# A change to a kernel

A Trainium2 kernel in Tile. Each change is traced through the code before it is run; then its result is given, and at the end why.

## The inputs

From the reference program:

~~~python
D_MODEL = 1024
BATCH = 1
SEQ = 512
DEPTH = 2
HEAD_DIM = 128
N_MEM_TOK = 256
MEM_HEADS = 4
MEM_W = MEM_HEADS * HEAD_DIM
A_GROUPS = ((128, 1), (512, 4), (2048, 16))
N_A_GROUPS = len(A_GROUPS)
A_HEADS = 8
A_W = A_HEADS * HEAD_DIM
B_Q_HEADS = 8
B_KV_HEADS = 2
B_GROUP = B_Q_HEADS // B_KV_HEADS
B_W = B_Q_HEADS * HEAD_DIM
B_KV_W = B_KV_HEADS * HEAD_DIM
MIX_W = A_W
BRANCH_W = MIX_W + MEM_W
IN_A = 3 * N_A_GROUPS * A_W + MEM_W + BRANCH_W
IN_B = B_W + 2 * B_KV_W + MEM_W + BRANCH_W
ROPE_THETA = 500000.0
ROT_DIM_A = HEAD_DIM // 4
AXIAL_THETA = 10000.0
GRID_W = 64
Q_BLOCK = 128
EPS = 1e-6
N_A = (DEPTH + 1) // 2
N_B = DEPTH // 2
kernel_name = 'hybrid_dilated_axial_gqa_encoder'
_drawn_inputs = setup_inputs
def setup_inputs(seed: int = 0) -> dict:
    key = jax.random.key(seed)
    ks = jax.random.split(key, 16)
    nrm = jax.random.normal
    f32 = jnp.float32
    return {
        'x': nrm(ks[0], (BATCH, SEQ, D_MODEL), f32),
        'mem': nrm(ks[1], (BATCH, N_MEM_TOK, D_MODEL), f32),
        'norm_g': 1.0 + 0.01 * nrm(ks[2], (DEPTH, D_MODEL), f32),
        'mem_norm_g': 1.0 + 0.01 * nrm(ks[3], (DEPTH, D_MODEL), f32),
        'w_mem_kv': nrm(ks[4], (DEPTH, D_MODEL, 2 * MEM_W), f32) * D_MODEL ** -0.5,
        'mem_qn_g': 1.0 + 0.01 * nrm(ks[5], (DEPTH, HEAD_DIM), f32),
        'mem_kn_g': 1.0 + 0.01 * nrm(ks[6], (DEPTH, HEAD_DIM), f32),
        'w_out': nrm(ks[7], (DEPTH, BRANCH_W, D_MODEL), f32) * BRANCH_W ** -0.5,
        'w_in_a': nrm(ks[8], (N_A, D_MODEL, IN_A), f32) * D_MODEL ** -0.5,
        'qn_a': 1.0 + 0.01 * nrm(ks[9], (N_A, N_A_GROUPS, HEAD_DIM), f32),
        'kn_a': 1.0 + 0.01 * nrm(ks[10], (N_A, N_A_GROUPS, HEAD_DIM), f32),
        'w_in_b': nrm(ks[11], (N_B, D_MODEL, IN_B), f32) * D_MODEL ** -0.5,
        'qn_b': 1.0 + 0.01 * nrm(ks[12], (N_B, HEAD_DIM), f32),
        'kn_b': 1.0 + 0.01 * nrm(ks[13], (N_B, HEAD_DIM), f32),
    }
def setup_inputs(seed=0):
    import zlib
    import numpy as np
    out = dict(_drawn_inputs(seed))
    spreads = {}
    factors = {'norm_g': 8.0,
     'mem_norm_g': 8.0,
     'mem_qn_g': 8.0,
     'mem_kn_g': 8.0,
     'qn_a': 8.0,
     'kn_a': 8.0,
     'qn_b': 8.0,
     'kn_b': 8.0}
    for name, (base, spread) in spreads.items():
        noise = np.random.default_rng([zlib.crc32(name.encode()), seed]).standard_normal(out[name].shape)
        drawn = base * np.exp(spread * noise) if base else spread * noise
        out[name] = __import__('jax').numpy.asarray(drawn.astype(out[name].dtype))
    for name, factor in factors.items():
        out[name] = (out[name] * factor).astype(out[name].dtype)
    return out
~~~

## The kernel

This version passes the check below. Parts that the changes do not touch are left out, as marked.

~~~python
import math
from contextlib import ExitStack
import numpy as np
import concourse.bass as bass
import concourse.tile as tile
from concourse import mybir
from concourse._compat import with_exitstack
F32 = mybir.dt.float32
F32R = mybir.dt.float32r
AF = mybir.ActivationFunctionType
ALU = mybir.AluOpType
AX = mybir.AxisListType
PSUM = bass.MemoryType.PSUM
DRAM = bass.MemoryType.DRAM
D, S, NM = 1024, 512, 256
EPS = 1e-6
QS = 128 ** -0.5
TCKW = {}
NBIG, NM4, NS2, SCRATCH = 7, 23, 14, 2048
RING, LEAD = 4, 2
BULK, ACTIVE, SET_AT, MEM_B, PREP_Y, PREP_B, HALF, SET_B = 2, 2, 15, 14, 1, 1, {"a": 3, "b": 3, "o": 0}, 12
MEM_STEP = 1, 1
MEM_D = 4
PAUSE = 2
DIRECT, DIRECT_B = (7,), (3, 4, 5, 6, 7)
LO_K, TURN_K, HI_V, LO_V = (4, 4), (8, 6), (1, 6), (9, 2)
PD = 2
EO = 2, 2, 1, 2, 2, 1
# ... lines 29 to 38 stand in the diff
class Driver:
    def __init__(self):
        self.slot = 0
        self.urgent = []
        self.bulk = []
        self.after = []
        self.first = []
        self.banks = []
    def release(self, gen, delay):
        self.banks.append([self.slot + delay, gen])
    def free(self):
        due = [t for t in self.banks if t[0] <= self.slot + 1]
        self.banks = [t for t in self.banks if t[0] > self.slot + 1]
        for _, gen in due:
            try:
                self.urgent.append([self.slot + 1 + max(1, next(gen)), gen])
            except StopIteration:
                pass
    def spawn(self, gen, delay=0):
        self.urgent.append([self.slot + delay, gen])
    def later(self, gen, delay=0):
        self.bulk.append([self.slot + delay, gen])
    def late(self, f):
        self.after.append(f)
    def soon(self, f):
        self.first.append(f)
    def _begin(self):
        first, self.first = self.first, []
        for f in first:
            f()
    def _step(self, q, t):
        try:
            t[0] = self.slot + max(1, next(t[1]))
        except StopIteration:
            q.remove(t)
    def tick(self, bulk=None):
        self.slot += 1
        self._begin()
        for t in list(self.urgent):
            if t[0] <= self.slot:
                self._step(self.urgent, t)
        n = bulk or BULK
        for t in self.bulk[:ACTIVE]:
            if n and t[0] <= self.slot:
                self._step(self.bulk, t)
                n -= 1
        for f in self.after:
            f()
        self.after = []
    def half(self):
        self._begin()
# ... lines 90 to 92 left out
        for f in self.after:
            f()
        self.after = []
# ... lines 96 to 100 left out
def trunk_kernel(ctx: ExitStack, tc: tile.TileContext, x, mem, wall, norm_g, mem_norm_g, gcol,
                 qn_a, kn_a, qn_b, kn_b, ident_d, mask_d, tab_a, tab_b, out):
    nc = tc.nc
    V, A, G, T = nc.vector, nc.scalar, nc.gpsimd, nc.tensor
    pool = ctx.enter_context(tc.tile_pool(name="pool", bufs=1))
    small = ctx.enter_context(tc.tile_pool(name="small", bufs=8))
    psum = ctx.enter_context(tc.tile_pool(name="psum", bufs=4, space=PSUM))
    dram = ctx.enter_context(tc.tile_pool(name="dram", bufs=4, space=DRAM))
    ctx.enter_context(tc.manual_schedule())
    drv = Driver()
# ... lines 111 to 122 left out
    def split(hi, lo, src, act=True):
        if act:
            A.copy(hi, src)
        else:
            V.tensor_copy(hi, src)
        V.tensor_tensor(lo, src, hi.bitcast(F32), ALU.subtract)
# ... lines 129 to 137 left out
    ORDER = ("21", "11", "T1", "T2", "22", "T3", "T4")
    LOADS = (("21", "21"), ("11", "11"), ("T1", "12"), ("T2", "22"), ("22", "22"), ("T3", "12"))
    GROUPS = {"T2": (2, 2), "T2b": (2, 2), "O1": (1, 4)}
    def pieces(kind):
        return 2 * GROUPS[kind][0] if kind in GROUPS else 4 if kind in ("W1", "W1b", "W1bs", "W1o") else 8
    class Weights:
        def __init__(self):
            self.items, self.last, self.need, self.allocs, self.sums = [], [], [], [], []
            self.users, self.kinds = {}, []
            g = 0
            for c in SEQ:
                kind, d = PLAN[c], sum(pieces(k) for k in PLAN[:c])
                base = len(self.items)
                if kind in GROUPS:
                    units, nb = GROUPS[kind]
                    if kind == "O1":
                        n = PLAN[c - 1] == "O1"
                        for x in range(2):
                            self.items.append((c, "P", x))
                            self.last.append(g + 5)
# ... lines 158 to 162 left out
                    for u in range(units):
                        for x in (2 * u, 2 * u + 1):
                            self.items.append((c, "P", x))
                            self.last.append(g + (u + 1) * nb - 1)
# ... lines 167 to 171 left out
                else:
                    n = 1 if kind in ("W1", "W1b", "W1bs", "W1o") else 2
                    at = {k: [d + i * n + x for x in range(n)] for i, k in enumerate(("11", "21", "12", "22") if kind == "W1o" else ("21", "11", "12", "22"))}
                    if kind == "W2c":
                        at = {k: [(d + 4 * (k[1] == "1") + o, w, x) for x in range(n)] for k, o, w in (("21", 0, 3), ("11", 1, 1), ("12", 1, 1), ("22", 0, 3))}
                    self.allocs += [((c, k, x), at[q][x], kind) for k, q in LOADS for x in range(n)]
                    for k in ORDER[:5] + ("T4", "T3") if kind == "W1o" else ORDER:
                        for x in range(n):
                            self.items.append((c, k, x))
                            self.last.append(g)
# ... lines 182 to 184 left out
                            if k != "T4":
                                self.users[c, k, x] = 1 if k in ("22", "T3") or k == "11" and c >= T1_DMA else 2
                            g += 1
                self.kinds += [kind] * (g - len(self.kinds))
            assert sum(pieces(k) for k in PLAN) == wall.shape[0]
# ... lines 190 to 218 left out
        def sum(self, force=False, want=None):
            for n, (key, d) in enumerate(self.sums[:8]):
# ... lines 221 to 225 left out
                if k == "T1" and c >= T1_DMA:
                    if not self.ripe(self.load_at, key, force):
                        continue
                    self.load(G, self.tile[key], d, accum_op=ALU.add)
                elif k == "T1":
                    if not (self.ripe(self.load_at, key, force, 4 if c in KEEP_C else None) and self.ripe(self.at, (c, "11", x), force)):
                        continue
                    V.tensor_tensor(self.tile[key], self.tile[key], self.tile[c, "11", x], ALU.add)
                    self.use((c, "11", x))
                elif k == "T2":
                    if not (self.ripe(self.load_at, key, force) and self.ripe(self.at, (c, "T1", x), force, 1 if c < T1_DMA else None)):
                        continue
                    G.dma_start(self.tile[key], self.tile[c, "T1", x], accum_op=ALU.add)
                    self.use((c, "T1", x))
                elif k == "T3":
                    if not self.ripe(self.load_at, key, force):
                        continue
                    self.load(G, self.tile[key], d, accum_op=ALU.add)
                else:
                    if not (self.ripe(self.lo_at, (c, "21", x), force, 1) and self.ripe(self.at, (c, "T2", x), force, T4_AT.get(c))):
                        continue
                    self.tile[key] = self.tile[c, "21", x]
                    G.dma_start(self.tile[key], self.tile[c, "T2", x], accum_op=ALU.add)
                    self.use((c, "T2", x))
# ... lines 250 to 253 left out
        def hi(self, force=False):
            i = self.n_hi
            if i >= len(self.items) or not self.ripe(self.at, self.items[i], force, 1 if self.items[i][1] == "T1" and self.items[i][0] < T1_DMA else None):
                return False
            if i >= RING and self.last[i - RING] > self.g - (not force and self.items[i - RING][1] != "P"):
# ... lines 259 to 262 left out
            A.copy(wh, self.tile[self.items[i]])
# ... lines 264 to 266 left out
        def lo(self):
# ... lines 268 to 271 left out
            V.tensor_tensor(wo, self.tile[key], wh.bitcast(F32), ALU.subtract)
# ... lines 273 to 284 left out
        def advance(self):
            self.g += 1
            for _ in range(1 if self.kinds[self.g] == "W1bs" else 2):
# ... lines 288 to 296 left out
            assert self.n_lo > self.taken, (self.g, self.taken)
            self.taken += 1
            return self.op[self.taken - 1]
    W = Weights()
    def chunk(units, nb, group, evac):
        ps = [None] * nb
        for u in range(units):
            w = []
            for h, l in (W.take(), W.take()):
                w += [(h[:, k * 512:(k + 1) * 512], l[:, k * 512:(k + 1) * 512]) for k in range(2)]
            for b in range(nb):
                if u == 0:
                    ps[b] = pj()
                group(w, u, b, ps[b])
                drv.free()
                if u == units - 1:
                    drv.release(evac(b, ps[b]), 2)
                W.advance()
                drv.tick()
    n_half = [0]
    PRODUCTS = (("12", 0, True), ("11", 1, True), ("S1", 0, True), ("S2", 1, False), ("S4", 0, False), ("S3", 1, False), ("22", 0, True))
    def s_chunk(n, act, ev, tokens=True, pre=None, half=False, soon=False, tight=False, place=None, pairs=False, K=4, tail=None):
        units, per = n // 256, 1024 // n
        bank, snap = [None, None, None], {}
        def keep(name, u, b):
            t = snap[name, u] = place({"z": "11", "s5": "22", "s2": "12", "s3": "21"}[name], u) if place else s2(name="sn")
            A.copy(t, b)
            yield 1
            if name in ("z", "s5") and tail:
                tail[0](name, u, t)
            if name == "s3":
                diff(u)
                yield 1
                yield from ev("22", u, snap["s5", u])
        def diff(u):
            if (u, "22") not in snap:
                c = snap[u, "22"] = snap["s5", u]
                V.tensor_tensor(c, c, snap["s3", u], ALU.subtract)
        def add(q, name, u, b):
            t = snap[name, u]
            if name == "s3":
                diff(u)
            if tail and q == "11":
                yield from tail[3](u, t, b)
                return
            V.tensor_tensor(t, b, t, ALU.subtract if q == "12" else ALU.add)
            if not tail:
                yield 1
            yield from ev(q, u, t)
        after = ((keep, "z"), (add, "11", "z"), (keep, "s5"), (keep, "s2"), (add, "12", "s2"), (keep, "s3"), (add, "21", "s3"))
        def mid(u, b):
# ... lines 348 to 355 stand in the diff
            if fresh:
                bank[s] = [(at if s == 2 else pj)() for _ in range(units)]
            for x in range(K // per):
                wh, wo = [t.rearrange("p (c k e) -> p k c e", c=2, e=256) if pairs else t.rearrange("p (k c) -> p k c", c=n) for t in W.take()]
                ah, al = act[a][:, 0], act[a][:, 1]
                def regions():
                    for b in range(2):
# ... lines 363 to 369 stand in the diff
                            mm_early(o, ah[:, k, ts], wh[:, k, c], al[:, k, ts], wh[:, k, c], False)
                        for k in range(per):
                            mm_late(o, ah[:, k, ts], wo[:, k, c], k == per - 1)
                        while ("21", 1) not in snap:
                            drv.free()
                            drv.tick()
                        tail[2](b, snap["21", b], snap["s5", b], o, c)
                    continue
                for b, k, kk, bs, o in regions():
                    if half and b and k == per // 2:
                        n_half[0] += 1
                        if n_half[0] % half == 0:
                            drv.half()
                    st = fresh and kk == 0 and (units == 2 or b == 0)
                    if tokens:
                        mm_early(o, ah[:, kk, bs], wh[:, k], al[:, kk, bs], wh[:, k], st)
                    else:
                        mm_early(o, wh[:, k, bs], ah[:, kk], wh[:, k, bs], al[:, kk], st)
                for b, k, kk, bs, o in regions():
                    if tokens:
                        mm_late(o, ah[:, kk, bs], wo[:, k], kk == K - 1)
                    else:
                        mm_late(o, wo[:, k, bs], ah[:, kk], kk == K - 1)
                drv.free()
                W.advance()
                if x == K // per - 1:
                    f, *arg = after[i]
                    for u in range(units):
                        d = 2 if f is keep or tight and i == 1 else 2 + u + (units == 1 and i == 6 and not soon)
                        drv.release(f(*arg, u, bank[s][u]), d)
                drv.tick()
    def rstd_of(ss, n):
        r = sm(n, "rstd")
        e = sm(n, "mse")
        G.tensor_scalar(e, ss, EPS, None, ALU.add)
        G.tensor_tensor(r, e, half[:, 0:n], ALU.pow)
        return r
    ident = pool.tile([128, 128], F32, name="ident")
    gc = pool.tile([128, 10], F32, name="gc")
    gk = pool.tile([128, 3], F32, name="gk")
    tabs = pool.tile([128, 2048], F32, tag="tabs", name="tabs", bufs=1)
    mask = tabs[:, 0:512]
    ropeA = tabs[:, 512:2048].rearrange("p (c b s e) -> p c b s e", c=2, b=4, s=6)
    half = pool.tile([128, 8], F32, name="half")
    rm = pool.tile([128, 6], F32, name="rm")
    ones = tabs[0:1, 0:128]
    V.memset(half, -0.5)
    V.memset(ones, 1.0)
    A.activation(small.tile([128, 1], F32, tag="sm1", name="warm"), half[:, 0:1], AF.Exp)
    class Act:
        def __init__(self, n):
# ... lines 421 to 426 left out
    def norm_1(xb, both=False):
        ss = sm(2, "ss")
        for j in range(2):
            jk = s2(name="sq")
            if both and j:
                V.tensor_tensor_reduce(jk, xb[j], xb[j], 1.0 / 1024.0, 0.0, ALU.mult, ALU.add, ss[:, j:j + 1])
            else:
                A.activation(jk, xb[j], AF.Square, scale=1.0 / 32.0, accum_out=ss[:, j:j + 1])
        r, e = sm(1, "rstd"), sm(1, "mse")
        G.tensor_tensor(e, ss[:, 0:1], ss[:, 1:2], ALU.add)
# ... lines 437 to 440 left out
    def turn4(src, hi, lo, mid=None):
        p = at("xT")
        for k in range(4):
            T.transpose(p[:, k * 128:(k + 1) * 128], src[:, k * 128:(k + 1) * 128], ident)
        p = p.rearrange("p (k t) -> p k t", k=4)
        if mid:
            mid()
# ... lines 448 to 456 left out
    def proj_t(act, sels, evac, mid=None):
        def group(w, u, b, p):
# ... lines 459 to 461 left out
            if mid:
                mid(u, b)
# ... lines 464 to 466 left out
        chunk(2, len(sels), group, evac)
# ... lines 468 to 479 left out
    def first_t(H, top, c):
        ps = [(k, turn4(top[j], *slot(H, k, c))) for k, j in (("12", 1), ("11", 0))]
        for k, p in ps:
            A.copy(whole(k, c), p)
    def diffs_t(H, low, c):
        f22 = whole("22", c)
        A.copy(f22, turn4(low[1], None, None))
# ... lines 487 to 489 left out
        V.tensor_tensor(s1, p, f22, ALU.subtract)
        V.tensor_tensor(s3, full["11", c], p, ALU.subtract)
        split(*slot(H, "S1", c), s1)
    def rest_t(H, c, ds, spread=False):
        def put(k, f):
            hi, lo = slot(H, k, c)
            A.copy(hi, f)
            (drv.soon if spread and c and k == "S2" else drv.late)(lambda: V.tensor_tensor(lo, f, hi.bitcast(F32), ALU.subtract))
        s1, s2_, s4, s3, f22 = [full.pop((k, c)) for k in ("S1", "11", "12", "S3", "22")]
        V.tensor_tensor(s2_, s1, s2_, ALU.subtract)
        if not spread:
            V.tensor_tensor(s4, s4, s2_, ALU.add)
        put("S2", s2_)
        if spread:
            yield ds[0] - 1
            V.tensor_tensor(s4, s4, s2_, ALU.add)
# ... lines 506 to 514 left out
    def head_sq(p, n=4, by=QS):
        ss = sm(n, "hss")
        for j in range(n):
            jk = small.tile([128, 128], F32, tag="junk", name="junk", bufs=2)
            A.activation(jk, p[:, j * 128:(j + 1) * 128], AF.Square, scale=by, accum_out=ss[:, j:j + 1])
# ... lines 520 to 534 left out
    def row_load(name, src):
        t = m4(name="row")
        nc.sync.dma_start(t, src.to_broadcast([128, D]))
# ... lines 538 to 555 left out
    def put_norm(q, gain, hi, lo, wait=0):
        drv.late(lambda: A.activation(hi, q, AF.Copy, scale=gain))
        if wait:
            yield wait
        drv.soon(lambda: V.scalar_tensor_tensor(lo, q, gain, hi.bitcast(F32), ALU.mult, ALU.subtract))
        yield 1
    def mem_kv(layer, M, mid=None):
# ... lines 563 to 565 left out
        def ev_k(b, p):
            r = head_sq(p) if layer else head_sq(p, by=rm[:, 2 + b:3 + b])
            def rest():
# ... lines 569 to 574 left out
                yield from put_norm(q, gk_m[layer], kt_[0][:, :, cs], kt_[1][:, :, cs], LO_K[layer])
            drv.release(rest(), 2)
            yield 1
        def ev_v(b, p):
            t = s2(name="vr") if layer else raw[:, b * 512:b * 512 + 512]
            A.activation(t, p, AF.Copy, scale=0.5 if layer else rm[:, 4 + b:5 + b])
            yield HI_V[layer]
            A.copy(vt_[0][:, b], t)
            yield LO_V[layer]
            V.tensor_tensor(vt_[1][:, b], t, vt_[0][:, b].bitcast(F32), ALU.subtract)
            yield 1
        proj_t(M, NAT[:2], ev_k, mid)
        proj_t(M, NAT[:2], ev_v)
        return kt_, vt_
    def pipeline(n, *stages, ready=None, step=1):
        last = max(k for k, _, _ in stages)
        for t in range(n + last):
            while ready and t < n and not ready(t):
                yield 1
            for k, f, late in stages:
                if 0 <= t - k < n:
                    if late:
                        drv.late(lambda f=f, i=t - k: f(i))
# ... lines 598 to 600 left out
    def mem_attn(qm, km, vm, put, step):
# ... lines 602 to 611 left out
        def exps(i):
            nm, den, rd, pp = pr[i]
            sp = sc.pop(i)
            for j in range(2):
                A.activation(pp[:, j], sp[:, j], AF.Exp, bias=nm[:, j:j + 1], accum_out=den[:, j:j + 1])
        def recip(i):
            V.reciprocal(pr[i][2], pr[i][1])
        def scale(i):
            _, _, rd, pp = pr[i]
            for j in range(2):
                A.activation(pp[:, j], pp[:, j], AF.Copy, scale=rd[:, j:j + 1])
# ... lines 623 to 630 left out
        def hi(i):
            A.copy(pts[i][0], tp[i])
        def lo(i):
            V.tensor_tensor(pts[i][1], tp.pop(i), pts[i][0].bitcast(F32), ALU.subtract)
# ... lines 635 to 644 left out
        def out_(i):
            h, b2 = divmod(i, 2)
            if b2:
                os = put(h)
                A.copy(os, oo.pop(h))
                put(h, os)
        yield from pipeline(8, (0, score, 0), (1, exps, 0), (6, pv, 0), (4, turn, 0), (2, scale, 0),
                            (0, top, 1), (1, recip, 1), (4, hi, 1), (4, lo, 1), (6, out_, 1), step=step)
    def out_rest(ys, acc, done, evac):
        def ev(n, b, p):
            while (n, b) not in done:
                yield 1
            V.tensor_tensor(acc[b][n], p, acc[b][n], ALU.add)
            yield 1
            yield from evac(n, b, acc[b])
        ws = []
        for bs in ((0, 1), (2, 3)):
            for n in range(2):
                if len(ws) == n:
                    ws.append([])
                    for h, l in (W.take(), W.take()):
                        ws[n] += [(h[:, k * 512:(k + 1) * 512], l[:, k * 512:(k + 1) * 512]) for k in range(2)]
                w = ws[n]
                for b in bs:
                    cs = slice(b * 128, (b + 1) * 128)
                    while any(y is None for y in ys):
                        drv.tick()
                    p = pj()
                    for k in range(4):
                        mm_early(p, ys[k][0][:, cs], w[k][0], ys[k][0][:, cs], w[k][1], k == 0)
                    for k in range(4):
                        mm_late(p, ys[k][1][:, cs], w[k][0], k == 3)
                    drv.free()
                    drv.release(ev(n, b, p), 2)
                    W.advance()
                    drv.tick()
    def gates(od, o_done, o_here, direct, forms=False):
        ys, yf, y_done, YW = [None] * 4, [None, None], set(), {}
        def gate(H, first, g, half=False):
# ... lines 684 to 686 left out
            def ev(q, u, t):
# ... lines 688 to 691 left out
                def load():
                    if "o" not in got and all(h in o_done for h in hs):
                        o = got["o"] = s2(name="og")
                        nc.sync.dma_start(o.rearrange("p (h t) -> p h t", h=2), od[h0:h0 + 2, :, ts].rearrange("h p t -> p h t"))
                        got[h0] = got[h0 + 1] = o.rearrange("p (h t) -> p h t", h=2)
                    for n, h in enumerate(hs):
                        if h in got:
                            continue
                        if h in o_here:
                            got[h] = o_here[h][:, None, ts].to_broadcast([128, 2, 256])
                        elif h in o_done and (hs[1 - n] in direct):
                            o = s2(name="og")[:, 0:256]
                            nc.sync.dma_start(o, od[h, :, ts])
# ... lines 705 to 714 left out
                A.activation(th, t, AF.Tanh, scale=0.5)
                yield 1
                V.scalar_tensor_tensor(t, th, 1.0, t, ALU.add, ALU.mult)
                yield 1
                if not all(h in got for h in hs):
# ... lines 720 to 723 left out
                    if not all(h in o_here for h in hs):
                        yield 1
                if g < 2:
                    times(yf[g][j][:, i * 512:(i + 1) * 512])
                    y_done.add((g, i, j))
# ... lines 729 to 731 left out
                if forms:
                    ys[2 * j + i] = t
                    return
                A.copy(yt[j][0][:, :, ts], tv)
                yield 1
                V.tensor_tensor(yt[j][1][:, :, ts], tv, yt[j][0][:, :, ts].bitcast(F32), ALU.subtract)
                y_done.add((g, i, j))
                if {(2, 0, j), (2, 1, j)} <= y_done:
                    for k in range(2):
                        ys[2 * j + k] = (yt[j][0][:, k], yt[j][1][:, k])
            s_chunk(256, H, ev, tokens=False, half=half, soon=g == 2)
        def prep_y():
            def wait(*gi):
                while not {(g, i, j) for g, i in gi for j in range(2)} <= y_done:
                    yield 1
            def put(k, src):
                t = big(F32R, "y" + k)
                for j in range(2):
                    js = slice(j * 512, (j + 1) * 512)
                    lo = t[:, 1024 + j * 512:1024 + (j + 1) * 512]
                    A.copy(t[:, js], src[j])
                    V.tensor_tensor(lo, src[j], t[:, js].bitcast(F32), ALU.subtract)
                YW[k] = t.rearrange("p (a k t) -> p a k t", a=2, k=4)
            while None in yf:
                yield 1
            a11, a21, a12, a22 = [[yf[g][j][:, i * 512:(i + 1) * 512] for j in range(2)] for g in range(2) for i in range(2)]
            yield from wait((1, 0))
            put("12", a12)
            yield 1
            yield from wait((0, 0))
            put("11", a11)
            yield 1
            yield from wait((0, 1), (1, 1))
            s1 = [s2(name="ys") for _ in range(2)]
            for j in range(2):
                V.tensor_tensor(s1[j], a21[j], a22[j], ALU.subtract)
            yield 1
            put("S1", s1)
            yield 1
            for j in range(2):
                V.tensor_tensor(s1[j], s1[j], a11[j], ALU.subtract)
            yield 1
            put("S2", s1)
            yield 2
            for j in range(2):
                V.tensor_tensor(a12[j], a12[j], s1[j], ALU.add)
            yield 1
            put("S4", a12)
            yield 1
            for j in range(2):
                V.tensor_tensor(a21[j], a11[j], a21[j], ALU.subtract)
            yield 1
            put("S3", a21)
            yield 2
            put("22", a22)
        YL = {}
# ... lines 788 to 795 stand in the diff
            put("12", ys[2])
            yield 1
            while ys[0] is None:
                yield 1
            put("11", ys[0])
            yield 1
            while ys[1] is None or ys[3] is None:
                yield 1
            a11, a21, a12, a22 = ys
            s1, s2_ = s2(name="yl"), s2(name="yl")
            V.tensor_tensor(s1, a21, a22, ALU.subtract)
            put("S1", s1)
            yield 1
            V.tensor_tensor(s2_, s1, a11, ALU.subtract)
            put("S2", s2_)
            yield 1
            V.tensor_tensor(a12, a12, s2_, ALU.add)
            put("S4", a12)
            yield 1
            put("22", a22)
            yield 1
            V.tensor_tensor(a21, a11, a21, ALU.subtract)
            put("S3", a21)
        return gate, prep_y, YW, (prep_l, YL) if forms else ys
    def out_proj(YW, ys, src, evac, tiles, half=False, last=None):
        acc, done = {}, set()
        def place(q, u):
            i = int(q[0]) - 1
            if 2 * i not in acc:
                for v, t in enumerate(tiles()):
                    acc[2 * i + v] = halves(t)
            return acc[2 * i + u][int(q[1]) - 1]
        def ev(q, u, t):
            b, n = 2 * (int(q[0]) - 1) + u, int(q[1]) - 1
# ... lines 830 to 842 stand in the diff
                yield 1
            V.tensor_tensor(acc[b][n], t, acc[b][n], ALU.add)
            yield from evac(n, b, acc[b])
        def sum_11(u, z, p):
            t = s2(name="sn")
            A.copy(t, p)
# ... lines 849 to 855 stand in the diff
            if name == "z":
                G.dma_start(acc[b][n], t, accum_op=ALU.add)
            else:
                V.tensor_tensor(t, t, acc[b][n], ALU.add)
        def sum_21(u, t, p):
            assert (0, 2 + u) in done
            V.tensor_tensor(t, p, acc[2 + u][0], ALU.add)
        def final(u, t, t22, p, c):
            V.tensor_tensor(t[:, c], p, t[:, c], ALU.add)
# ... lines 865 to 871 stand in the diff
    mt = [m4(name="m") for _ in range(2)]
    nc.scalar.dma_start(ident, ident_d)
    row0 = m4(name="row0")[0:1, :]
    nc.sync.dma_start(row0, mem_norm_g[0:1, :])
    nc.sync.dma_start(mt[0][:, 0:512], mem[0:128, 0:512])
    W.dma(2)
    nc.sync.dma_start(mt[1], mem[128:256])
    nc.sync.dma_start(mt[0][:, 512:1024], mem[0:128, 512:1024])
    W.dma(2)
    row_load("x", norm_g[0:1, :])
    W.dma(2)
    tabA = s2(name="tabA")[:, 0:256].rearrange("p (b c d) -> p b c d", b=2, c=4)
    grA = s2(name="grA")[:, 0:192].rearrange("p (s c) -> p s c", s=6)
    nc.sync.dma_start(gc, gcol)
    for c in range(4):
        nc.sync.dma_start(xt[c], xv[c])
        if c % 2 and c < 3:
            W.dma(2)
    H, H2 = {}, {}
    xb = [halves(t) for t in xt]
    def prep():
        n = {}
        for c in range(5):
            if c < 4:
                n[c] = norm_1(xb[c], c == 2)
            if c:
                norm_2(xb[c - 1], n[c - 1], rows["x"])
            if 1 < c < 4:
                first_t(H, xb[c - 2], c - 2)
            yield 1
        def forms(c):
            yield from diffs_t(H, xb[2 + c], c)
            yield 3
            yield from rest_t(H, c, (2, 2, 2))
        drv.spawn(forms(1), 1)
        yield from forms(0)
    def setup():
        nc.sync.dma_start(mask, mask_d)
        nc.sync.dma_start(tabA, tab_a.rearrange("p (b c d) -> p b c d", b=2, c=4))
        nc.sync.dma_start(grA[:, 0:3], qn_a[0:1, :, 0:32].to_broadcast([128, 3, 32]))
        nc.sync.dma_start(grA[:, 3:6], kn_a[0:1, :, 0:32].to_broadcast([128, 3, 32]))
        yield 4
        V.tensor_tensor(gk, gc[:, 0:3], gc[:, 3:6], ALU.mult)
        V.tensor_scalar(gk, gk, QS, None, ALU.mult)
        V.tensor_scalar(gc[:, 6:8], gc[:, 6:8], QS, None, ALU.mult)
        V.memset(gk[0:32, :], 1.0)
        V.tensor_scalar(grA[:, 0:3], grA[:, 0:3], QS, None, ALU.mult)
        yield 6
        for cs_ in range(2):
            V.tensor_tensor(ropeA[:, cs_], tabA[:, cs_, :, None, :].to_broadcast([128, 4, 6, 32]),
                            grA[:, None].to_broadcast([128, 4, 6, 32]), ALU.mult)
# ... lines 923 to 935 left out
    def square(b, j):
        A.activation(s2(name="sq"), mb[b][j], AF.Square, scale=1.0 / 32.0, accum_out=ss[b][:, j:j + 1])
    def factor(b):
        e = sm(1, "mse")
        G.tensor_tensor(e, ss[b][:, 0:1], ss[b][:, 1:2], ALU.add)
# ... lines 941 to 970 left out
    drv.spawn(prep(), PD)
    drv.spawn(setup(), SET_AT)
# ... lines 973 to 979 left out
    s_chunk(512, H, ev_v0, tight=True)
    od = dram.tile([12, 128, S], F32, name="od", bufs=1)
    o_done, o_here = set(), {}
    def put_od(i, t=None):
        if t is None:
            return s2(name="o")
        if i in DIRECT:
            o_here[i] = t
            return
        nc.sync.dma_start(od[i], t)
        o_done.add(i)
    qm = [[m4(F32R, "qm").rearrange("p (h t) -> p h t", h=2) for _ in range(2)] for _ in range(2)]
    seen = [0]
    def ev_qm(q, u, t):
# ... lines 994 to 1003 left out
        yield from put_norm(p, gq_m[0], hi, lo)
        seen[0] += 1
    s_chunk(256, H, ev_qm)
    def mem_a():
        while seen[0] < 4:
            yield 1
        yield from mem_attn(qm, km, vm, lambda h, t=None: put_od(8 + h, t), MEM_STEP[0])
    drv.later(mem_a())
    def head_chunk(h):
# ... lines 1013 to 1017 left out
        def ev(q, u, t):
# ... lines 1019 to 1022 left out
            if j:
                A.copy(v12[:, b], t[:, 256:512].rearrange("p (a e) -> p a e", a=2))
# ... lines 1025 to 1031 left out
            V.tensor_tensor(xn[:, 0:n, 0:16], ta[:, 0:n, 0:16], tb_[:, 0:n, 16:32], ALU.subtract)
            V.tensor_tensor(xn[:, 0:n, 16:32], ta[:, 0:n, 16:32], tb_[:, 0:n, 0:16], ALU.add)
# ... lines 1034 to 1036 left out
            def put():
                if j:
                    A.activation(ks[:, 0, cs], p[:, 0], AF.Copy, scale=gk[:, 1:2])
                    V.tensor_scalar(ks[:, 1, cs], p[:, 1], gk[:, 2:3], None, ALU.mult)
                else:
                    A.copy(qs[:, :, cs], p[:, 1:3])
                    A.copy(qk0[:, 0].rearrange("p (a c) -> p c a", c=4)[:, b], p[:, 0])
                    V.tensor_scalar(qk0[:, 1].rearrange("p (a c) -> p c a", c=4)[:, b], p[:, 3], gk[:, 0:1], None, ALU.mult)
                n_done[0] += 1
            drv.late(put)
        s_chunk(512, H, ev)
        return qk0, qs, ks, v12, n_done
    MB = 3.0e38
    def attn_a(h, qk0, qs, ks, v12, n_done):
# ... lines 1051 to 1055 left out
        def exps():
            for o, b, c0, c1 in todo:
                A.activation(prob[o][:, b, c0:c1], prob[o][:, b, c0:c1], AF.Exp, bias=st[:, o, 0, b:b + 1],
# ... lines 1059 to 1062 left out
        for o in range(2):
            new = []
            for b2 in range(2):
# ... lines 1066 to 1081 left out
                def top(mine=mine, sp=sp):
                    for i, (o, b, c0, c1) in enumerate(mine):
                        V.tensor_tensor_reduce(prob[o][:, b, c0:c1], sp[:, i, c0:c1], mask[:, o * 256 + c0:o * 256 + c1],
                                               -1.0, MB, ALU.add, ALU.min, st[:, o, 0, b:b + 1])
                drv.late(top)
# ... lines 1087 to 1118 left out
        V.tensor_tensor(d[:, 0], nm, own[:, :, 0], ALU.subtract)
        V.tensor_tensor(d[:, 1], nm, oth_[:, :, 0], ALU.subtract)
        e = small.tile([128, 2, 8], F32, tag="e", name="e", bufs=2)
        drv.soon(lambda: A.activation(e, d, AF.Exp))
# ... lines 1123 to 1128 left out
        V.tensor_tensor(dn, w[:, 0], w[:, 1], ALU.add)
# ... lines 1130 to 1138 left out
        def scale(o):
            for b in range(4):
                c0, c1 = (64 if o == 0 and b == 0 else 0), (192 if o == 0 and b == 3 else 256)
                pb = prob[o][:, b, c0:c1]
                if h == 7:
                    A.activation(pb, pb, AF.Copy, scale=c[:, o, b:b + 1])
                else:
                    V.tensor_scalar(pb, pb, c[:, o, b:b + 1], 0.5, ALU.mult, ALU.mult)
        def turn(o):
            if o:
                parts = [[(b, k) for b in range(4)] for k in range(2)]
                pts[o] = m4(name="pT").rearrange("p (k t) -> p k t", k=2)
            else:
                parts = [[(0, 0), (3, 1), (0, 1), (1, 0)], [(1, 1), (2, 0), (2, 1), (3, 0)]]
                pts[o] = [m4(F32R, "pT") for _ in range(2)]
            for i, part in enumerate(parts):
                pt = at("pt")
                for n, (b, k) in enumerate(part):
                    T.transpose(pt[:, n * 128:(n + 1) * 128], prob[o][:, b, k * 128:(k + 1) * 128], ident)
                def copy(pt=pt, i=i):
                    if o:
                        (V.tensor_copy if i else A.copy)(pts[o][:, i], pt)
                    else:
                        js = slice(i * 512, (i + 1) * 512)
                        split(pts[0][0][:, js], pts[0][1][:, js], pt)
                drv.late(copy)
        def split_v0():
            v = [s2(F32R, "v0").rearrange("p (b e) -> p b e", b=4) for _ in range(2)]
            split(v[0], v[1], v0)
            return v
        def pv(o):
            oo = at("oo")
            if o:
                for b in range(4):
                    cs = slice(b * 128, (b + 1) * 128)
                    for k in range(2):
                        T.matmul(oo[:, cs], v12[:, b, k], pts[o][:, k, cs], start=(k == 0), stop=(k == 1), skip_group_check=True)
            else:
                vh, vl = v0s
                for m in range(4):
                    ms = slice(m * 256, (m + 1) * 256)
                    q = oo[:, (m - 1) * 128:(m + 1) * 128] if m else oo.rearrange("p (b t) -> p b t", b=4)[:, 0:4:3]
                    mm3(q, vh[:, m], vl[:, m], pts[0][0][:, ms], pts[0][1][:, ms], m == 0, m == 3)
            def comb():
                if o:
                    A.copy(rs, oo)
                else:
                    V.tensor_tensor(rs.rearrange("p (b a) -> p b a", b=4), oo.rearrange("p (a b) -> p b a", b=4),
                                    rs.rearrange("p (b a) -> p b a", b=4), ALU.add)
            drv.late(comb)
        scale(1)
        yield Y[6]
        scale(0)
        turn(1)
        yield Y[7] + (h == 7)
        turn(0)
        v0s = split_v0()
        yield Y[8]
        pv(1)
        yield Y[9]
# ... lines 1199 to 1205 stand in the diff
        else:
            if c == "b":
                drv.spawn(prep_y(), PREP_Y)
            gate(H, *{"m": (8, 0), "a": (0, 1), "b": (4, 2)}[c])
    x1d = dram.tile([4, 128, D], F32, name="x1d", bufs=1)
    row_load("x1", norm_g[1:2, :])
    def ev_o(n, b, x1):
        if n:
            for j in range(2):
                nc.sync.dma_start(x1d[b][:, j * 512:(j + 1) * 512], x1[j])
            r = norm_1(x1)
            yield EO[0]
            norm_2(x1, r, rows["x1"])
            yield EO[1]
            if b < 2:
                first_t(H2, x1, b)
            else:
                yield from diffs_t(H2, x1, b - 2)
                yield EO[2]
                yield from rest_t(H2, b - 2, (EO[3] + b - 2, *EO[4:]), True)
    drv.spawn(mem_norm(1), MEM_B)
    out_proj(YW, ys, xv, ev_o, lambda: [m4(name="acc") for _ in range(2)])
    ropeB = pool.tile([128, 2048], F32, tag="tabs", name="tabs", bufs=1).rearrange("p (a c b e) -> p a c b e", a=2, c=2, b=4)
    def setup_b():
        tb_raw = s2(name="tbraw").rearrange("p (c b e) -> p c b e", c=2, b=4)
        nc.sync.dma_start(tb_raw, tab_b.rearrange("p (c b e) -> p c b e", c=2, b=4))
        grB = s2(name="grB")[:, 0:256].rearrange("p (a e) -> p a e", a=2)
        nc.sync.dma_start(grB[:, 0], qn_b.to_broadcast([128, 128]))
        nc.sync.dma_start(grB[:, 1], kn_b.to_broadcast([128, 128]))
        yield 4
        for qk in (1, 0):
            if not qk:
                V.tensor_scalar(grB[:, 0], grB[:, 0], QS, None, ALU.mult)
            for cs_ in range(2):
                V.tensor_tensor(ropeB[:, qk, cs_].rearrange("p b (h e) -> p b h e", h=2),
                                tb_raw[:, cs_, :, None, :].to_broadcast([128, 4, 2, 64]),
                                grB[:, qk].rearrange("p (h e) -> p h e", h=2)[:, None].to_broadcast([128, 4, 2, 64]), ALU.mult)
                yield 1
    drv.spawn(setup_b(), SET_B)
    od_b = dram.tile([12, 128, S], F32, name="odb", bufs=1)
    o_done_b, o_here_b = set(), {}
    def put_ob(i, t=None):
        if t is None:
            return s2(name="o")
        if i in DIRECT_B:
            o_here_b[i] = t
            return
        nc.sync.dma_start(od_b[i], t)
        o_done_b.add(i)
    def turn_h(t):
# ... lines 1256 to 1263 left out
    def ev_qmb(q, u, t):
# ... lines 1265 to 1271 left out
        yield from put_norm(p, gq_m[1], hi, lo)
        seen_b[0] += 1
    s_chunk(256, H2, ev_qmb)
    def mem_b():
        while seen_b[0] < 4:
            yield 1
        yield from mem_attn(qm_b, km, vm, lambda h, t=None: put_ob(8 + h, t), MEM_STEP[1])
    drv.later(mem_b())
    def rope_b(t, qk, tab, d):
# ... lines 1281 to 1288 left out
        V.tensor_tensor(x[:, :, 0:64], ta[:, :, 0:64], sb[:, :, 64:128], ALU.subtract)
        V.tensor_tensor(x[:, :, 64:128], ta[:, :, 64:128], sb[:, :, 0:64], ALU.add)
        yield d[2]
    def ev_rot(t, qk, tab, hi, lo, d):
# ... lines 1293 to 1296 left out
        yield from rope_b(t, qk, tab, d)
        p = turn_h(t) if tab[1] > 1 else transpose4(t.rearrange("p (a e) -> p a e", e=128), n)[:, 0:n]
        drv.late(lambda: A.copy(hi, p))
        drv.soon(lambda: V.tensor_tensor(lo, p, hi.bitcast(F32), ALU.subtract))
# ... lines 1301 to 1305 left out
    def ev_qkv(q, u, t):
# ... lines 1307 to 1309 left out
        if j:
            hi, lo = [v[:, b] for v in vb]
            A.activation(hi, t[:, 256:512], AF.Copy, scale=0.5)
            yield from ev_rot(t[:, 0:256], 1, (b, 1), *[v[:, :, cs] for v in kbT], YB["k"])
            V.scalar_tensor_tensor(lo, t[:, 256:512], 0.5, hi.bitcast(F32), ALU.mult, ALU.subtract)
            k_done[b] = drv.slot
        else:
            cs = slice(u * 128, (u + 1) * 128)
            yield from ev_rot(t, 0, (b, 1), *[v[i][:, :, cs] for v in qs_b[0]], YB[0])
            q_done.update((0, b, j) for j in range(2))
    def attn_b():
# ... lines 1321 to 1330 left out
        def exps(i):
            nm, den, rd, pp = pr[i]
            A.activation(pp, sc.pop(i), AF.Exp, bias=nm, accum_out=den)
        def recip(i):
            V.reciprocal(pr[i][2], pr[i][1])
        def scale(i):
            _, _, rd, pp = pr[i]
            A.activation(pp, pp, AF.Copy, scale=rd)
# ... lines 1339 to 1346 left out
        def hi(i):
            b2, j = divmod(i, 2)
            A.copy(pts[b2][0][:, :, j * 128:(j + 1) * 128], tp[i])
        def lo(i):
            b2, j = divmod(i, 2)
            qs = slice(j * 128, (j + 1) * 128)
            V.tensor_tensor(pts[b2][1][:, :, qs], tp.pop(i), pts[b2][0][:, :, qs].bitcast(F32), ALU.subtract)
# ... lines 1354 to 1363 left out
        def out_(i):
# ... lines 1365 to 1367 left out
            if b % 2:
                A.copy(rs[h][:, (b - 1) * 128:(b + 1) * 128], oo.pop(i))
            if b == 3:
                put_ob(h, rs[h])
        yield from pipeline(32, (0, score, 0), (1, exps, 0), (4, pv, 0), (3, turn, 0), (2, scale, 0),
# ... lines 1373 to 1375 left out
    s_chunk(512, H2, ev_qkv, pairs=True)
    qs_b.append([[m4(F32R, "qb").rearrange("p (h t) -> p h t", h=4) for _ in range(2)] for _ in range(2)])
    def ev_q(q, u, t):
        i, j = int(q[0]) - 1, int(q[1]) - 1
        yield from ev_rot(t, 0, (2 * i, 2), *[v[i][:, 2 * j:2 * j + 2] for v in qs_b[1]], YB[1])
        q_done.update((1, 2 * i + n, j) for n in range(2))
    s_chunk(256, H2, ev_q)
    gate, prep_y, YW, ys = gates(od_b, o_done_b, o_here_b, DIRECT_B, True)
    gate(H2, 8, 0, HALF.get("m"))
    gate(H2, 0, 1, HALF.get("a"))
    drv.spawn(prep_y(), PREP_B)
    gate(H2, 4, 2, HALF.get("b"))
# ... lines 1388 to 1391 left out
    def acc_b():
        t = big(name="acc")
# ... lines 1394 to 1396 left out
    out_proj(YW, ys, x1d, ev_o2, acc_b, HALF.get("o"), last_o2)
# ... lines 1398 to 1405 left out
def _weights(w_in_a, w_in_b, w_mem_kv, w_out):
# ... lines 1407 to 1418 left out
    for c in A_ORDER:
        if c.isdigit():
# ... lines 1421 to 1465 left out
def kernel(**inputs):
    import concourse.bacc as _bacc
    from concourse.bass_utils import run_bass_kernel_spmd as _run
# ... lines 1469 to 1479 left out
~~~

## The check

Each version is built for the chip and then run in the instruction-level simulator with its race detector on. The run must end, and the outputs must be finite and agree with the reference within bounds. A version can fail by a data race, a semaphore race, a deadlock, NaN or inf, wrong values, a read of memory that it has not written, or a refusal by the build. The simulator fills memory that was never written with NaN and refuses most reads of bytes that still belong to an earlier tile. Tile gives a tile its slot at its first write; tiles of one tag take their slots in the order in which the code first writes them, while other ready work may be reordered; a deadlock over slots is found when the kernel is built. The race detector takes semaphore waits and drains, with what follows from them, as order. Queue order serves between TensorE's matmuls and transposes, except in the row-tile case below; on another engine it does not order a compute instruction's write after an earlier compute instruction's read, whatever the distance. It also counts as data races, when nothing orders them, two engines on one PSUM bank and 32-partition quadrant, reads included; two matmuls from different row tiles of one tiling mode into one bank and quadrant; and two Pool instructions in which different Q7 cores both read or both write the same 16 partitions, the cores being counted from each operand's start partition. A wait on an engine's compute instruction covers its earlier compute instructions. Most reads of SBUF or PSUM bytes last written under another tensor's name are refused, padding included.

## Change 1, to the kernel above

~~~diff
--- before.py
+++ after.py
@@ -29,10 +29,10 @@
 YB = {"m": (2, 2), "k": (1, 1, 1), 0: (1, 2, 1), 1: (1, 2, 1)}
 Y = [3, 2, 2, 2, 3, 2, 2, 1, 1, 1]
 A_ORDER = "01234567mab"
-PLAN = ["W2"] + ["T2"] * 2 + ["W1", "W2s"] + ["W2" if c.isdigit() else "W1" for c in A_ORDER[1:]] + ["W2"] + ["O1"] * 2 + ["T2b"] * 2 + ["W1bs", "W2c"] + ["W1b"] * 4 + ["W2b", "W1o"]
+PLAN = ["W2"] + ["T2"] * 2 + ["W1", "W2s"] + ["W2" if c.isdigit() else "W1" for c in A_ORDER[1:]] + ["W2", "W1o"] + ["T2b"] * 2 + ["W1bs", "W2c"] + ["W1b"] * 4 + ["W2b", "W1o"]
 SEQ = [1, 2, 0] + list(range(3, len(PLAN)))
 T4_AT = {4: 4}
-T1_DMA = 17
+T1_DMA = 16
 SUM_AT = {"T1": 7, "T3": 10}
 KEEP_C = {0: 14, 3: 14, 4: 12}
 KEEP = {"T2": 8, "T2b": 6, "O1": 6, "W1": 9, "W2": 10, "W2s": 9, "W1bs": 9, "W2c": 9, "W1b": 7, "W2b": 9, "W1o": 7}
@@ -348,8 +348,14 @@
             t = snap["21", u] = s2(name="sn")
             tail[1](u, t, b)
             yield 1
+        def fin(u, b):
+            t, c = snap["21", u], snap["s5", u]
+            V.tensor_tensor(t, b, t, ALU.add)
+            V.tensor_tensor(c, c, b, ALU.subtract)
+            yield 1
+            yield from tail[4](u, t, c)
         if tail:
-            after = after[:5] + ((mid,),)
+            after = after[:5] + ((mid,), (fin,))
         for i, (a, s, fresh) in enumerate(PRODUCTS[:5] + (("22", 2, True), ("S3", 1, False)) if tail else PRODUCTS):
             while a not in act:
                 drv.tick()
@@ -363,7 +369,7 @@
                         o = bank[s][b] if units == 2 else bank[s][0][:, b * 256:(b + 1) * 256]
                         for k in range(per):
                             yield b, k, x * per + k, slice(b * 128, (b + 1) * 128), o
-                if tail and i == 6:
+                if tail and tail[2] and i == 6:
                     for b, c in ((0, slice(0, 512)), (1, slice(0, 512))):
                         o, ts = bank[s][b][:, c], slice(b * 128, (b + 1) * 128)
                         for k in range(per):
@@ -788,8 +794,8 @@
         def prep_l():
             def put(k, src):
                 t = m4(F32R, "yl" + k)
-                drv.late(lambda: A.copy(t[:, 0:512], src))
-                drv.soon(lambda: V.tensor_tensor(t[:, 512:1024], src, t[:, 0:512].bitcast(F32), ALU.subtract))
+                A.copy(t[:, 0:512], src)
+                V.tensor_tensor(t[:, 512:1024], src, t[:, 0:512].bitcast(F32), ALU.subtract)
                 YL[k] = t.rearrange("p (a k t) -> p a k t", a=2, k=2)
             while ys[2] is None:
                 yield 1
@@ -830,13 +836,9 @@
             G.dma_start(t, src[b][:, n * 512:(n + 1) * 512], accum_op=ALU.add)
             yield 2
             done.add((n, b))
-        if last:
-            prep_l, YL = ys
-            drv.spawn(prep_l())
+        prep_l, YL = ys
+        drv.spawn(prep_l())
         s_chunk(512, YW, ev, half=half, tight=True, place=place)
-        if not last:
-            out_rest(ys, acc, done, evac)
-            return
         def ev_l(q, u, t):
             b, n = 2 * (int(q[0]) - 1) + u, int(q[1]) - 1
             while (n, b) not in done:
@@ -849,7 +851,8 @@
             yield 1
             G.dma_start(acc[u][0], t, accum_op=ALU.add)
             yield 1
-            yield from evac(0, u, acc[u])
+            if last:
+                yield from evac(0, u, acc[u])
         def sum_kept(name, u, t):
             b, n = (u, 0) if name == "z" else (2 + u, 1)
             assert (n, b) in done
@@ -865,7 +868,7 @@
             last(0, 2 + u, t, c)
             V.tensor_tensor(t22[:, c], t22[:, c], p, ALU.subtract)
             last(1, 2 + u, t22, c)
-        s_chunk(512, YL, ev_l, tight=True, K=2, tail=(sum_kept, sum_21, final, sum_11))
+        s_chunk(512, YL, ev_l, tight=True, K=2, tail=(sum_kept, sum_21, last and final, sum_11, lambda u, *o: evac(1, 2 + u, o)))
     xv = x.rearrange("(p c) d -> c p d", c=4)
     xt = [m4(name="x") for _ in range(4)]
     rows = {}
@@ -1199,7 +1202,7 @@
         pv(0)
         yield 2
         put_od(h, rs)
-    gate, prep_y, YW, ys = gates(od, o_done, o_here, DIRECT)
+    gate, prep_y, YW, ys = gates(od, o_done, o_here, DIRECT, True)
     for c in A_ORDER:
         if c.isdigit():
             drv.later(attn_a(int(c), *head_chunk(int(c))))
~~~

### Trace

**Step 1. Hunks in order.**
- PLAN: the two `O1` entries become one `W1o` at index 16; `T1_DMA` goes from 17 to 16. Touches weight items, `wall` indices and ring counts.
- `s_chunk`: adds `fin`, and `after` gains a seventh entry. Touches `bank[1]`, `snap["21", u]`, `snap["s5", u]`.
- The special i == 6 path now also needs `tail[2]`.
- `prep_l.put`: the copy and subtract are issued at once rather than through `late`/`soon`.
- `out_proj`: `prep_l` is always spawned; the `out_rest` call goes.
- `sum_11`: `evac(0, …)` runs only under `last`.
- The tail tuple gains a fifth entry; its third is None in the first layer.
- The first layer's `gates` gets `forms=True`. The SBUF tags affected are m4 (`yl`) and s2 (`sn`, `yl`).

**Step 2. Plan indices and wall count.** Old list: W2 at 15, O1 at 16 and 17, T2b at 18 and 19, W1bs at 20. New list: W2 15, W1o 16, T2b 17 and 18, W1bs 19, last W1o 26. `pieces("O1")` is 2·1 = 2, twice 4; `pieces("W1o")` is 4. The sum compared with `wall.shape[0]` is unchanged, and so is the base of every later chunk.

Is the layout inside those four pieces right? The old `out_rest` took, for each n, two pieces of 2 k-blocks by 512 columns. That gives k 0–1 at n=0, k 2–3 at n=0, then the same for n=1: quadrants 11, 21, 12, 22. The `W1o` map enumerates `("11", "21", "12", "22")`, the same sequence. The existing pieces serve without a change to `_weights`.

**Step 3. T1_DMA.** With 16, chunk 16 satisfies `c >= T1_DMA`: T1 is formed by `self.load(G, …, accum_op=ALU.add)`, and `users` of "11" is 1, agreeing with the branch that makes no `use` of "11". Old chunks 20 and later, now 19 and later, stay above; chunks 15 and earlier stay below. The smaller keys of `T4_AT` and `KEEP_C` (0, 3, 4) do not move. Whether the omitted lines 190 to 218 name a chunk number cannot be seen.

**Step 4. Item order against products.** For `W1o` the items run 21, 11, T1, T2, 22, T4, T3 with n=1, seven steps. The tail runs 12, 11, S1, S2, S4, 22, S3 with K=2, per=2, one W step each. The pairs are 22·T4 and S3·T3, as wanted. Seven takes, seven advances: the counts agree.

**Step 5. The i == 6 path.** In the first layer `last` is None, so `last and final` is None and the printed test falls through to the normal loops. `bank[1]` already holds 11 + S2, and S3 adds to it with fresh False, so `st` is False. At the end `after[6]` is `(fin,)`, `arg` is empty, and `fin(u, bank[1][u])` is released. In the second layer the special path ends in `continue`, so `fin` is never reached there.

**Step 6. Does fin run before mid has set `snap["21", u]`?** Let i=0 be slot t0. mid is released at t0+5 with d = 2+u, so due t0+7 and t0+8; `free` takes entries up to slot+1, hence they run at t0+6 and t0+7. fin is due t0+8 and t0+9 and runs at t0+7 and t0+8. At t0+7 mid(1) and fin(0) share one `free`, in list order. Each mid precedes its fin, and mid writes the s2 tile in its first step.

**Step 7. Who drains fin?** `tick` does not visit `banks`; only `free` does. After `out_proj` the two T2b chunks follow in PLAN order; a `chunk` calls `drv.free()` after every group. fin(0) and fin(1) are therefore traced at the first two groups. In the PLAN's order the first two T2b groups take two `pj` banks; the S4 banks were read by the "12" adds at t0+5 and t0+6, before that. The bank-1 reads come before a third request.

**Step 8. The arithmetic.** `final` computed t = p + t and t22 = t22 − p. fin computes t = b + t and c = c − b, with identical operands: t is 22·T4 plus `acc[2+u][0]` from `sum_21`, and c is s5 plus `acc[2+u][1]` from `sum_kept`. Both additions of the source are thus included once. Each V instruction has one PSUM input, so the PSUM page's limit is kept.

**Step 9. The asserts on done.** The first chunk's last "21" adds are released at t0−1, due t0+1+u, run at t0 and t0+1; ev issues its DMA at t0+2 and t0+3, and `done` follows at t0+4 and t0+5. `sum_21` needs it at t0+6 and t0+7. For s5, the "22" entry comes at about t0+3 and the assert at t0+5. Waiting for `YL` only postpones the reader, and before the first product these adds as well. These hold.

**Step 10. Does the upper half still get its normalisation?** `ev_o` acts only when n is 1. `sum_11` adds into `acc[u][0]` at about t0+4; `sum_kept` for z at t0+3; the "12" add reaches `ev_l` at t0+5 or later and then `evac(1, u, acc[u])`. Both accumulating DMAs into `acc[u][0]` are traced before `norm_1` reads it, and Tile makes the reader wait. Skipping `evac(0, …)` loses nothing.

**Step 11. The lower half's new buffers.** `evac(1, 2 + u, o)` passes the tuple (t, c), two [128, 512] s2 tiles. `ev_o` indexes `x1[j]`, so shape and column half agree. The DMA into `x1d[b]` precedes `norm_2`, and Tile tracks the write after read.

**Step 12. prep_l made immediate.** `put("12", ys[2])` now reads a12 before the later in-place add. S1, S2 and S4 are put after their values exist; a21 is overwritten after S1 used it. Immediate issue narrows the window; A and V are ordered through Tile.

**Step 13. Slots.** m4 has 23. A rough count for the first layer's tail: acc 4, yl 7, row 1, plus the weight tiles and the memory branch, whose allocations are partly omitted. The old path held `yt` instead of `yl`. In s2 (14), four x1 tiles now live until `diffs_t`, beside transposed forms. The helper `whole` is not printed, so the total cannot be formed. A cycle over s2 remains a possibility, not a shown fault.

**Step 14. Timing of mem_norm(1).** It is spawned 14 slots after `out_proj` starts; the tail is now 7 slots rather than 8. Whether the second memory projection waits for its operand lies in omitted lines.

**Step 15. Weighing.** No printed line yields a wrong value, an unordered access or an illegal operand. The remaining risks are a slot deadlock in s2 or m4, then the one-slot shorter lead for the memory norm. The riskiest new access is fin's read of `snap["21", u]` and `bank[1]`; it is closed by `drv.release(f(*arg, u, bank[s][u]), d)` with mid due one slot earlier. A pass is expected, with deadlock as the main alternative.

Verdict before the run: it passes the check (chance of passing: 66 in 100).

### Result

The version passed the check.

## Why change 1 passed

A near version read memory that it had not written, or went out of bounds:

~~~text
RuntimeError: Attempt to read data for sbuf tensor yl12_7545 (id: 1527) accessed memory that's potentially conflicting with
  - pT_7308 (line 114, id: 1493)
~~~

From that version to this one:

~~~diff
--- before.py
+++ after.py
@@ -795,6 +795,6 @@
             def put(k, src):
                 t = m4(F32R, "yl" + k)
-                drv.late(lambda: A.copy(t[:, 0:512], src))
-                drv.soon(lambda: V.tensor_tensor(t[:, 512:1024], src, t[:, 0:512].bitcast(F32), ALU.subtract))
+                A.copy(t[:, 0:512], src)
+                V.tensor_tensor(t[:, 512:1024], src, t[:, 0:512].bitcast(F32), ALU.subtract)
                 YL[k] = t.rearrange("p (a k t) -> p a k t", a=2, k=2)
             while ys[2] is None:
~~~

Riskiest is the hand-over of a `yl` tile to the matmuls. In the near version `put` published `YL[k]` at once but deferred the fills: `drv.late` runs at the end of that tick, `drv.soon` only in the next tick's `_begin`. `s_chunk` leaves `while a not in act: drv.tick()` as soon as the key exists. If the key appears in the last tick before the product, the copy into `t[:, 0:512]` is traced, but the subtract into `t[:, 512:1024]` comes only after `mm_early` has read the low half through `act[a][:, 1]`.

Tile orders a read only behind writes traced before it, so the bytes still belonged to `pT_7308`. The message names `yl12_7545`, and "12" is the first product's key. It does not name the reading instruction; the matmul is likely.

Here `A.copy(t[:, 0:512], src)` and the `V.tensor_tensor` are both traced before `YL[k]` is set, however late `ys[2]` arrives. The first layer newly takes this path through `drv.spawn(prep_l())` and `forms` True. In the passing kernel only the second layer ran it; likely its `YL` was ready a tick or more earlier. The rule is the stated check (earlier tile's bytes), matched by the message.

On a chip. No chip run of this version is shown, and a pass in the simulator leaves that open.

The trace in hindsight. The forecast was right, but the deciding place was only brushed. Step 12 handled the `put` lines, yet checked the values and the overwriting of sources: "Immediate issue narrows the window". It did not see that a key published before its low half could be read unwritten; immediate issue removes that gap. Step 9's "Waiting for `YL` only postpones the reader" concerns the readers behind the `done` asserts, which hold with either form of `put`; no step asked whether leaving that wait means that both halves of the tile are written. Recounted: four pieces, seven products, mid at t0+6 and t0+7, fin at t0+7 and t0+8 all agree, if no wait loop ticks. Steps 3, 13 and 14 leaned on left-out lines; the pass settles their slot, weight and memory-norm doubts for the build and simulator. How late `ys[2]` is in the first layer is not printed.

To carry over. When a helper with deferred writes is given a new caller, compare the moment its key is published with the tick in which its last half is traced, since a consumer that waits on the key alone may read first.
